# A change to a kernel

A Trainium2 kernel in raw Bass. Each change is traced through the code before it is run; then its result is given, and at the end why.

## The inputs

From the reference program:

~~~python
D_MODEL = 1024
BATCH = 1
SEQ = 256
DEPTH = 2
GRID_W = 64
CTX_LEN = 256
N_HEADS = 8
Q_LORA = 256
KV_LORA = 128
QK_NOPE = 64
QK_ROPE = 32
V_HEAD = 64
ATT_WIDTH = N_HEADS * V_HEAD
ATT_SCALE = (QK_NOPE + QK_ROPE) ** -0.5
ROPE_BASE = 10000.0
Q_BLOCK = 128
FOURIER_WIDTH = 256
POOL_WINDOWS = (2, 4, 8, 16)
POOL_GROUP = 64
POOL_WIDTH = POOL_GROUP * len(POOL_WINDOWS)
N_BRANCH = 3
IN_WIDTH = Q_LORA + KV_LORA + QK_ROPE + FOURIER_WIDTH + POOL_WIDTH + N_BRANCH * D_MODEL
SPLITS = (Q_LORA, Q_LORA + KV_LORA, Q_LORA + KV_LORA + QK_ROPE,
          Q_LORA + KV_LORA + QK_ROPE + FOURIER_WIDTH,
          Q_LORA + KV_LORA + QK_ROPE + FOURIER_WIDTH + POOL_WIDTH)
PEER_HEADS = 8
N_KEYS = 128
N_EXPERTS = N_KEYS * N_KEYS
PEER_QDIM = 256
PEER_TOPK = 16
TOKEN_BLOCK = 128
EPS = 1e-6
DEPTH_2 = 1
HEAD_DIM = 64
ATT_WIDTH_2 = D_MODEL // 2
RWKV_WIDTH = D_MODEL - ATT_WIDTH_2
ATT_HEADS = ATT_WIDTH_2 // HEAD_DIM
RWKV_HEADS = RWKV_WIDTH // HEAD_DIM
AAA_LORA = 64
def setup_inputs(seed=0):
    out = dict(first_inputs(seed))
    for name, value in second_inputs(seed + 1).items():
        if name != "x":
            out[name + "_2"] = value
    return out
def setup_inputs(seed=0):
    import zlib
    import numpy as np
    out = dict(_drawn_inputs(seed))
    spreads = {}
    factors = {'ctx': 3.729,
     'b_mod': 3.685,
     'norm1_g': 5.989,
     'norm2_g': 4.273,
     'b_gate': 8.0,
     'q_norm_g': 8.0,
     'kv_norm_g': 8.0,
     'pool_scale': 7.913,
     'final_g': 2.793,
     'norm1_g_2': 4.937,
     'q_norm_g_2': 8.0,
     'k_norm_g_2': 8.0,
     'w_decay_up_2': 7.856,
     'k_k_2': 5.664,
     'k_a_2': 4.375,
     'lnx_g_2': 8.0,
     'lnx_b_2': 33.274,
     'norm2_g_2': 8.0,
     'peer_w_query_2': 3.573,
     'peer_sub_keys1_2': 3.729,
     'peer_sub_keys2_2': 3.695,
     'peer_u_2': 4.027,
     'peer_v_2': 3.595}
    for name, (base, spread) in spreads.items():
        noise = np.random.default_rng([zlib.crc32(name.encode()), seed]).standard_normal(out[name].shape)
        drawn = base * np.exp(spread * noise) if base else spread * noise
        out[name] = __import__('jax').numpy.asarray(drawn.astype(out[name].dtype))
    for name, factor in factors.items():
        out[name] = (out[name] * factor).astype(out[name].dtype)
    return out
~~~

## The kernel

This version passes the check below. Parts that the changes do not touch are left out, as marked.

~~~python
import math
import numpy as np
import concourse.bass as bass
import concourse.mybir as mybir
from contextlib import ExitStack
F32 = mybir.dt.float32
U32 = mybir.dt.uint32
I32 = mybir.dt.int32
ALU = mybir.AluOpType
ACT = mybir.ActivationFunctionType
AX = mybir.AxisListType.X
M, AD, SU = ALU.mult, ALU.add, ALU.subtract
D = 1024
# ... lines 14 to 17 left out
PATTERNS = ((128, 1), (512, 4), (2048, 16))
def const_tables():
# ... lines 20 to 25 stand in the diff
        return m.reshape(2, 128, -1).transpose(1, 0, 2)
    a = 2.0 * np.pi * ((t[:, None] * t[None, :]) % 256) / 256.0
    c["cos"] = halves(np.cos(a) / 16.0)
# ... lines 29 to 55 left out
        sel[q, i, 32 * q + s] = 1.0
    c["sel"] = sel.transpose(1, 0, 2)
# ... lines 58 to 67 stand in the diff
SLOTS = {"three": [0, 1, 2], "two": [0, 1], "third": [2]}
BRANCH = (("w_oa", 4), ("w_ob", 2), ("w_oc", 2))
ND = NU = 4
GK = 16
LAG = GK + 2
NEXT = 128
# ... lines 74 to 81 left out
        self.i, self.n, self.at, self.ap = i, n, at, ap
class Mem:
    def __init__(self, arena, *ranges):
        self.arena, self.free = arena, [list(r) for r in ranges]
# ... lines 86 to 101 left out
class Walk:
    def __init__(self, e, K):
        self.e, self.K, self.S = e, K, K.S
        self.got, self.put, self.known, self.latest, self.before = {}, {}, {}, None, None
        self.uses = [0] * 8
        self.rings = {k: Ring(v) for k, v in RINGS.items()}
        self.ring = self.rings["wide"]
# ... lines 109 to 111 left out
        self.rows, self.units = 0, 0
        self.base = 0
    def wait_ge(self, sem, value):
        if value > self.known.get(sem.name, 0):
            self.e.wait_ge(sem, value)
            self.known[sem.name] = value
    def next(self, sem, n=1):
        self.got[sem.name] = self.got.get(sem.name, 0) + n
        return sem, self.got[sem.name]
    def inc(self, sem, n=1):
        self.put[sem.name] = self.put.get(sem.name, 0) + n
        self.before, self.latest = self.latest, (sem, self.put[sem.name])
        return sem, n
    def own(self):
        return self.latest
    def follow(self, inc):
        at = self.before if inc else self.latest
        if at:
            self.wait_ge(*at)
    def mark(self, name):
        self.K.marks[name] = self.latest
    def bank(self, ring=None):
        ring = ring or self.ring
        i = ring.ids[ring.turn % len(ring.ids)]
        ring.turn += 1
        self.uses[i] += 1
        return Bank(i, self.uses[i], self.K.psum[:, 512 * i:512 * i + 512])
    def vacant(self, b):
        return self.S.free[b.i], b.n - 1
    def full(self, b):
        return self.S.full[b.i], b.n
    def drained(self, b):
        return self.S.free[b.i], b.n
    def fill(self, b):
        self.before, self.latest = self.latest, (self.S.full[b.i], b.n)
        return self.S.full[b.i], 1
    def drain(self, b):
        self.before, self.latest = self.latest, (self.S.free[b.i], b.n)
        return self.S.free[b.i], 1
    def load(self, parts=1):
        i = self.slot.ids[self.slot.turn % len(self.slot.ids)]
        self.slot.turn += 1
        self.wuse[i] += 1
        self.wfull[i] += 16 * parts
        return Load(i, self.wuse[i], (self.S.w[i], self.wfull[i]), self.K.wbuf[i])
    def row(self):
        n = self.rows
        self.rows += 1
        return n, self.K.rowbuf[n % 4], (self.S.row[n % 4], 16 * (n // 4 + 1))
    def weave(self, front, back, rate, rings=("front", "back"), slots=(None, None), done=()):
        ring, slot = self.ring, self.slot
        done, owed, hold, steps, left = set(done), 0.0, 0, 0, True
# ... lines 164 to 191 left out
        self.ring, self.slot = ring, slot
    def run(self, stage):
        for _ in stage:
            self.units += 1
    def X(self, t):
        return self.K.XR[:, t, :] if t < 2 else self.K.CR[:, t - 2, :]
    def fence(self):
        self.next(self.S.fence_vector)
        self.next(self.S.fence_scalar)
    def settled(self):
        for sem in (self.S.fence_vector, self.S.fence_scalar):
            self.wait_ge(sem, self.got.get(sem.name, 0) or self.put.get(sem.name, 0))
    def until(self, stage, what):
        done = set()
# ... lines 206 to 211 left out
    def units_of(self, n):
        for _ in range(n):
            yield
    def begin(self):
        pass
    def modvec(self, l, at, js):
        yield from self.units_of(len(js))
    def modulate(self, l, g, i0, who, HT):
        yield from self.units_of(4)
# ... lines 221 to 252 left out
    def gather(self, tiles, tables, gelu, rows):
        total = NEXT * len(tiles)
        for s in range(total + LAG):
            yield (tiles[s // NEXT], s % NEXT // 32) if s < total and s % 32 == 0 else None
        self.base += total
    def folded(self, n):
        pass
    def keys_in(self):
# ... lines 261 to 282 stand in the diff
        yield from self.units_of(34)
    def prep(self, bf, d, chunks):
        yield from self.units_of(9)
# ... lines 286 to 293 left out
    def main(self):
        K, A, NB = self.K, self.K.A, self.K.NB
        GR, BG, BCR, GR2 = K.GR, K.BG, K.BCR, K.GR2
# ... lines 297 to 299 left out
        tables, gelu, gelu2 = (A["peer_down"], A["peer_up"]), ACT.Gelu_apprx_tanh, ACT.Gelu
# ... lines 301 to 312 left out
        QT, AFP = m0(8, 256), m0(8, 256)
# ... lines 314 to 343 left out
        pm = area((after_c, NB))
# ... lines 345 to 389 left out
        self.slot, self.ring = self.slots["two"], self.rings["back"]
        queries = self.peer_q(0, 0, pt, HTp, QA)
        done = self.until(queries, (0, 0))
# ... lines 393 to 396 left out
        self.slot, self.ring = self.slots["three"], self.rings["wide"]
# ... lines 398 to 414 left out
        pm = area((BG + 2048, NB))
        QA, pt = pm(16, 256), peer_top(pm)
        self.run(self.modulate(1, A["norm2_g"][1], 3, 0, HTc))
        self.fence()
        self.slot, self.ring = self.slots["two"], self.rings["back"]
# ... lines 420 to 444 stand in the diff
            yield from preps(0)
        def preps(bt):
            for d in range(2):
                yield from self.prep(bt % 2, d, chunks_of(bt, d))
        self.weave(recur_and_first(), self.attend2(), 2.0, rings=("step", "attend"))
# ... lines 450 to 460 left out
        pm = area((BG, NB))
        QA, pt = pm(16, 256), peer_top(pm)
        self.slot, self.ring = self.slots["two"], self.rings["back"]
        queries = self.peer_q(2, 0, pt, K.HT2, QA)
        done = self.until(queries, (0, 0))
# ... lines 466 to 491 left out
class Vector(Walk):
    def tt(self, o, a, b, op, inc=None, free=False):
        if not free:
            self.follow(inc)
        self.e.tensor_tensor(o, a, b, op).then_inc(*(inc or self.inc(self.S.vec)))
    def ts(self, o, a, s1, s2, op0, op1, inc=None, free=False):
        if not free:
            self.follow(inc)
        if s2 is None:
            self.e.tensor_scalar(o, a, s1, None, op0).then_inc(*(inc or self.inc(self.S.vec)))
        else:
            self.e.tensor_scalar(o, a, s1, s2, op0, op1).then_inc(*(inc or self.inc(self.S.vec)))
    def stt(self, o, a, s, b, op0, op1, inc=None, free=False, accum=None):
        if not free:
            self.follow(inc)
        self.e.scalar_tensor_tensor(o, a, s, b, op0, op1, accum_out=accum).then_inc(*(inc or self.inc(self.S.vec)))
    def copy(self, o, a, inc=None):
        self.follow(inc)
        self.e.tensor_copy(o, a).then_inc(*(inc or self.inc(self.S.vec)))
    def red(self, o, a, op, inc=None):
        self.follow(inc)
        self.e.tensor_reduce(o, a, AX, op).then_inc(*(inc or self.inc(self.S.vec)))
    def recip(self, o, a, inc=None):
        self.follow(inc)
        self.e.reciprocal(o, a).then_inc(*(inc or self.inc(self.S.vec)))
    def memset(self, o, v, inc=None):
        self.follow(inc)
        self.e.memset(o, v).then_inc(*(inc or self.inc(self.S.vec)))
    def fence(self):
        self.e.memset(self.K.token_v, 0.0).then_inc(*self.inc(self.S.fence_vector))
        self.wait_ge(*self.next(self.S.fence_scalar))
    def begin(self):
        K, S = self.K, self.S
# ... lines 525 to 527 left out
        self.tt(K.svb, K.svb, K.cv, M, inc=self.inc(S.silu))
        self.wait_ge(*self.next(S.x_in, 16 * 7))
    def modvec(self, l, at, js):
        K, S = self.K, self.S
# ... lines 532 to 544 left out
    def norm_scale(self, o, w):
        S = self.S
        self.wait_ge(*self.next(S.norm_squares))
        self.ts(o, o, 1.0 / w, 1e-6, M, AD, inc=self.inc(S.norm_mean))
        self.wait_ge(*self.next(S.norm_root))
        self.recip(o, o)
    def modulate(self, l, g, i0, who, HT):
        K, S = self.K, self.S
        (n0, gr, g_in), (n1, sc, sc_in), (n2, sh, sh_in) = self.row(), self.row(), self.row()
# ... lines 554 to 578 left out
        K = self.K
# ... lines 580 to 588 left out
        self.tt(x2, r[2], r[0], AD, inc=turned and self.inc(turned))
    def qkv(self, l, t, z, m, QT=None, KT=None, VV=None):
        K, S = self.K, self.S
# ... lines 592 to 631 left out
        K, S = self.K, self.S
        rs, nm, mx = K.small[:, 16:24], K.small[:, 24:32], K.small[:, 32:40]
        PB, PT, at = bufs
# ... lines 635 to 665 left out
        K = self.K
# ... lines 667 to 712 left out
        n0, g, g_in = self.row()
# ... lines 714 to 734 left out
        S = self.S
# ... lines 736 to 743 left out
        e, S, n = self.e, self.S, len(v)
# ... lines 745 to 771 left out
        K, S = self.K, self.S
# ... lines 773 to 813 left out
    def gather(self, tiles, tables, gelu, rows):
        K, S = self.K, self.S
        base, total = self.base, NEXT * len(tiles)
        for s in range(total + LAG):
# ... lines 818 to 834 left out
            if u >= 0:
# ... lines 836 to 844 left out
                if k == 0:
                    if c:
                        self.wait_ge(S.tile_done, c // NEXT)
# ... lines 848 to 855 left out
    def fold(self, t, c, n0, gr, g_in):
        K, S = self.K, self.S
        self.wait_ge(*g_in)
        self.wait_ge(S.up_tensor, c + 1)
        self.tt(K.tpb, K.ap, gr[:, 0:512], M, inc=self.inc(S.sum_read))
        self.tt(self.X(t)[:, 0:512], self.X(t)[:, 0:512], K.tpb, AD)
# ... lines 862 to 908 stand in the diff
        ss, mx, nm, rs = K.small[:, 0:8], K.small[:, 8:16], K.small[:, 16:24], K.small[:, 24:32]
        rows = K.rows2
        for t in range(2):
            for c0, dst, g in ((0, K.QN, "q_norm_g_2"), (512, K.KN, "k_norm_g_2")):
# ... lines 913 to 923 left out
                self.wait_ge(*self.full(b))
                yield
        inner, out = Ring(self.ring.ids[:-1]), Ring(self.ring.ids[-1:])
        def scores(t, h):
# ... lines 928 to 933 left out
            self.wait_ge(*self.full(b))
            self.stt(bi, b.ap[:, 0:256], 0.125, bi, M, AD, inc=self.drain(b))
# ... lines 936 to 944 left out
        for t in range(2):
            ab = self.bank(out)
# ... lines 947 to 956 left out
    def recur(self):
        K, S = self.K, self.S
        rows, s8, s8b = K.rows2, K.small[:, 40:48], K.small[:, 48:56]
# ... lines 960 to 1010 left out
        K, S = self.K, self.S
# ... lines 1012 to 1022 left out
        self.tt(Q, K.ident.unsqueeze(1).to_broadcast([128, 4, 128]), Mt, SU, inc=self.inc(S.inverse0))
# ... lines 1024 to 1050 left out
        self.tt(Q, Q, units4(b.ap), SU, inc=self.drain(b))
# ... lines 1052 to 1055 left out
        self.memset(self.K.ST, 0.0, inc=self.inc(self.S.state))
        yield
    def steps(self, bf, bt):
        K, S = self.K, self.S
        for ci in range(2):
            for d in range(2):
                b = self.bank()
                self.wait_ge(*self.full(b))
                self.tt(K.UE[d], groups(b.ap), K.hbn4, M, inc=self.drain(b))
                yield
            for d in range(2):
                pr, c = slice(64 * d, 64 * d + 64), chunks_of(bt, d)[ci]
                b2, b3 = self.bank(), self.bank()
                self.wait_ge(*self.full(b2))
                self.tt(K.ST[pr, :], K.ST[pr, :], b2.ap[pr, :], AD, inc=self.drain(b2))
                pc = K.PI[pr, c, :, 31 if d == 0 else 0]
                self.tt(heads(K.ST[pr, :]), heads(K.ST[pr, :]), pc.unsqueeze(2).to_broadcast([64, 8, 64]), M, inc=self.inc(S.state))
                self.wait_ge(*self.full(b3))
                self.tt(K.YE[d], groups(b3.ap), K.hb4, M, inc=self.drain(b3))
                yield
    def close(self):
        K, S = self.K, self.S
        s8, rows = K.small[:, 40:48], K.rows2
        for t in range(2):
# ... lines 1080 to 1092 left out
            self.tt(K.S2, K.S2, K.BON[:, t, :], AD)
            self.tt(K.MIX[:, t, 512:1024], K.S2, K.GG[:, t, :], M, inc=self.inc(S.mixed))
            for j in range(2):
# ... lines 1096 to 1101 stand in the diff
        n = len(src)
        for i, (o, x) in enumerate(src):
            ins = self.e.transpose(o, x, self.K.ident)
            if i == n - 1 and fill:
                ins.then_inc(*self.fill(b))
    def fence(self):
        self.wait_ge(*self.next(self.S.fence_vector))
        self.wait_ge(*self.next(self.S.fence_scalar))
# ... lines 1110 to 1112 left out
    def modvec(self, l, at, js):
        K = self.K
        m, c0 = (2, 0) if l < 2 else (1, 2)
        for j in js:
            s = self.load()
            w = s.ap.rearrange("p (k n) -> p k n", n=512)
            b = self.bank()
            self.wait_ge(*s.at)
            self.wait_ge(*self.vacant(b))
            for k in range(8):
                i = self.mm(b.ap[0:m, :], K.svb[:, k, c0:c0 + m], w[:, k, :], k == 0, k == 7)
            i.then_inc(*self.fill(b))
            self.mark(("w", s.i, s.n))
            yield
    def modulate(self, l, g, i0, who, HT):
        K, S = self.K, self.S
        self.row(), self.row(), self.row()
        for n, t in enumerate((2 * who, 2 * who + 1)):
            self.wait_ge(*self.next(S.modulated))
            for j in range(2):
                b = self.bank()
                self.wait_ge(*self.vacant(b))
                self.turn4(b, [(b.ap[:, 128 * i:128 * i + 128], K.H2[:, t, 512 * j + 128 * i:512 * j + 128 * i + 128]) for i in range(4)])
                self.hT = b
                yield
    def block(self, s, n):
        return s.ap[:, 0:8 * n].rearrange("p (k n) -> p k n", n=n)
    def tok_major(self, l, c0, n, dst, HTs):
# ... lines 1141 to 1143 left out
        for i in range(2 * len(HTs)):
            HT = HTs[i // 2]
            b = self.bank()
            self.wait_ge(*self.vacant(b))
            for k in range(8):
                ins = self.mm(b.ap[:, 0:n], HT[:, k, 128 * (i % 2):128 * (i % 2) + 128], w[:, k, 0:n], k == 0, k == 7)
# ... lines 1150 to 1162 left out
        S, sq, n = self.S, self.sq, t % 2
# ... lines 1164 to 1205 left out
    def attend(self, nk, bufs, QT, kvs, AT):
        PB, PT, at = bufs
# ... lines 1208 to 1218 left out
        def values(t, h, bs, ab):
# ... lines 1220 to 1226 left out
            for i in range(nk):
                VV = kvs[i // 2][1]
# ... lines 1229 to 1247 left out
        K, sq = self.K, self.sq
# ... lines 1249 to 1342 left out
        S = self.S
# ... lines 1344 to 1360 left out
    def peer_first(self, l, t, QA, blk):
        K = self.K
# ... lines 1363 to 1365 left out
        for j in range(4):
            hp = 4 * blk + j
            kt = K.KE[:, 128 * (hp % 2):128 * (hp % 2) + 128] if l == 2 else K.KE[:, 128 * hp:128 * hp + 128]
            ins = self.mm(b.ap[:, 128 * j:128 * j + 128], QA[:, hp, 128 * i:128 * i + 128], kt, True, True)
        ins.then_inc(*self.fill(b))
        yield
        for _ in range(5):
# ... lines 1373 to 1375 left out
        for _ in range(ha, hb, 4):
            for _ in range(5):
                yield
        for _ in range(6):
# ... lines 1380 to 1385 left out
    def gather(self, tiles, tables, gelu, rows):
        K, S = self.K, self.S
        base, total = self.base, NEXT * len(tiles)
        for s in range(total + LAG):
# ... lines 1390 to 1392 left out
            if u >= 0:
# ... lines 1394 to 1397 left out
                if k == 0 and c:
                    self.wait_ge(S.sum_read, c // NEXT)
                self.mm(K.ap, K.dg[c % 4], K.us[c % NU][:, 0:512], k == 0, k == NEXT - 1).then_inc(*self.inc(S.up_tensor))
# ... lines 1401 to 1427 stand in the diff
        for t in range(2):
            for dst in (K.QN, K.KN):
# ... lines 1430 to 1435 left out
        self.wait_ge(*self.drained(b))
        inner, out = Ring(self.ring.ids[:-1]), Ring(self.ring.ids[-1:])
        def scores(t, h):
            b = self.bank(inner)
            self.wait_ge(*self.vacant(b))
            self.mm(b.ap[:, 0:256], K.QT2[0:64, h, 128 * t:128 * t + 128], K.KT2[0:64, h, :], True, True).then_inc(*self.fill(b))
# ... lines 1442 to 1444 left out
        def values(t, h, ab):
# ... lines 1446 to 1451 left out
            self.wait_ge(*self.drained(b))
            for i in range(2):
                ins = self.mm(ab.ap[:, 64 * h:64 * h + 64], K.PT2[h % 2][:, 128 * i:128 * i + 128], K.Z2[:, i, 1024 + 64 * h:1088 + 64 * h], i == 0, i == 1)
            if h == 7:
                ins.then_inc(*self.fill(ab))
            yield
        for t in range(2):
            ab = self.bank(out)
# ... lines 1460 to 1467 left out
        K, S = self.K, self.S
# ... lines 1469 to 1510 left out
        K, S = self.K, self.S
# ... lines 1512 to 1522 left out
        def prod(l, r, rows=slice(0, 128)):
# ... lines 1524 to 1576 left out
        prod(K.AR, Q, rows=pr)
# ... lines 1578 to 1584 left out
        K, S = self.K, self.S
# ... lines 1586 to 1627 left out
        K, S = self.K, self.S
# ... lines 1629 to 1635 left out
class Scalar(Walk):
    def act(self, o, i, f, inc=None, scale=1.0, bias=0.0, accum=None, free=False):
# ... lines 1638 to 1640 left out
    def evict(self, b, o, i, scale=1.0):
        self.wait_ge(*self.full(b))
        self.act(o, i, ACT.Copy, scale=scale, inc=self.drain(b))
    def fence(self):
        K, S = self.K, self.S
        self.act(K.token_s, K.token_s2, ACT.Copy, inc=self.inc(S.fence_scalar))
        self.wait_ge(*self.next(S.fence_vector))
    def take_row(self, src, stored=False):
        n, buf, there = self.row()
        if n >= 4:
            self.wait_ge(*self.K.marks["row", n - 4])
        if stored:
            for i in range(2):
                self.wait_ge(self.S.mod_out[i], self.put[self.S.mod_out[i].name])
        latest = self.latest
        self.e.dma_start(buf, src.partition_broadcast(128)).then_inc(*self.inc(self.S.row[n % 4], 16))
        self.latest = latest
        return n, buf, there
    def take_mod(self, l, who, i):
        return self.take_row(self.K.modd[2 * l + who, 1024 * i:1024 * i + 1024], True)
    def begin(self):
        K, S = self.K, self.S
# ... lines 1663 to 1670 left out
        self.act(K.svb, K.cv, ACT.Sigmoid, inc=self.inc(S.silu_sig))
        self.wait_ge(*self.next(S.x_in, 16 * 7))
    def modvec(self, l, at, js):
        K, S = self.K, self.S
        m = 2 if l < 2 else 1
        for j in js:
            md = K.arena[0:m, at + 1024 + 512 * (j % 2):at + 1536 + 512 * (j % 2)]
            b = self.bank()
            self.wait_ge(*self.drained(b))
            latest = self.latest
            self.e.dma_start(K.modd[2 * l:2 * l + m, 512 * j:512 * j + 512], md).then_inc(*self.inc(S.mod_out[j % 2], 16))
            self.latest = latest
            yield
    def norm_scale(self, x, o, junk):
        S = self.S
        self.act(junk, x, ACT.Square, accum=o, inc=self.inc(S.norm_squares))
        self.wait_ge(*self.next(S.norm_mean))
        self.act(o, o, ACT.Sqrt, inc=self.inc(S.norm_root))
    def modulate(self, l, g, i0, who, HT):
        K, S = self.K, self.S
        self.take_row(g)
        self.take_mod(l, who, i0 + 1)
        self.take_mod(l, who, i0)
        for n, t in enumerate((2 * who, 2 * who + 1)):
            self.norm_scale(self.X(t), K.small[:, t:t + 1], K.H2[:, t, :])
            for j in range(2):
                b = self.bank()
                self.evict(b, HT[:, 4 * j:4 * j + 4, 128 * n:128 * n + 128], b.ap.rearrange("p (i n) -> p i n", n=128))
                yield
# ... lines 1700 to 1709 left out
        K, n = self.K, t % 2
# ... lines 1711 to 1732 left out
        K, S = self.K, self.S
        rs, nm = K.small[:, 16:24], K.small[:, 24:32]
        PB, PT, at = bufs
# ... lines 1736 to 1777 left out
        K = self.K
# ... lines 1779 to 1817 left out
        for _ in range(6):
            yield
    def peer_pick(self, t, ha, hb):
        K, S = self.K, self.S
        for _ in range(1 + 5 * len(range(ha, hb, 4)) + 6):
# ... lines 1823 to 1825 left out
        self.act(gt, gt, ACT.Exp, inc=self.inc(S.gate_exp))
# ... lines 1827 to 1831 left out
    def gather(self, tiles, tables, gelu, rows):
        K, S = self.K, self.S
        base, total = self.base, NEXT * len(tiles)
        for s in range(total + LAG):
# ... lines 1836 to 1856 left out
            u = s - LAG
            if u >= 0 and u % NEXT == NEXT - GK:
                self.take_mod(*rows[u // NEXT])
# ... lines 1860 to 1881 stand in the diff
        ss, nm, rs = K.small[:, 0:8], K.small[:, 16:24], K.small[:, 24:32]
        for t in range(2):
            for tr in (K.QT2, K.KT2):
# ... lines 1885 to 1904 left out
        for t in range(2):
            ab = self.bank(out)
# ... lines 1907 to 1911 left out
            self.wait_ge(*self.drained(ab))
            yield
    def recur(self):
        K, S = self.K, self.S
# ... lines 1916 to 1956 left out
        K = self.K
# ... lines 1958 to 2004 left out
        K, S = self.K, self.S
# ... lines 2006 to 2013 left out
class Pool(Walk):
    def gather(self, tiles, tables, gelu, rows):
        K, S = self.K, self.S
# ... lines 2017 to 2035 left out
                self.fetch(K.us[c % NU], up, K.EI[:, tiles[n], k:k + 1], S.up_in[c % NU])
        self.base += total
# ... lines 2038 to 2059 stand in the diff
            self.wait_ge(*self.K.marks["w", s.i, s.n - 1])
        if s.i == 2 and self.base:
            self.wait_ge(self.S.down, self.base)
        self.e.dma_start(f(s.ap), src).then_inc(self.S.w[s.i], 16)
    def block(self, src, c0, n):
        self.fetch(self.load(), lambda a: a[:, 0:8 * n].rearrange("p (k n) -> p k n", n=n), src[:, c0:c0 + n].rearrange("(k p) n -> p k n", p=128))
    def begin(self):
        K, S = self.K, self.S
        self.e.dma_start(K.K0, K.A["k0"]).then_inc(S.const_in, 16)
        self.e.dma_start(K.cv, K.A["cvec"].rearrange("p (k n) -> p k n", n=3)).then_inc(S.const_in, 16)
    def modvec(self, l, at, js):
        K, A, S = self.K, self.K.A, self.S
# ... lines 2072 to 2076 left out
        for j in js:
            cs = slice(512 * j, 512 * j + 512)
            if j > 1:
                self.wait_ge(*K.marks["bias", l, j - 2])
            self.e.dma_start(K.arena[0:m, at + 512 * (j % 2):at + 512 * (j % 2) + 512],
                             biases[0, cs].partition_broadcast(m)).then_inc(S.bias_in[j % 2], 16)
# ... lines 2083 to 2087 left out
    def small_weights(self, l):
        A = self.K.A
# ... lines 2090 to 2093 left out
    def gates(self, l, srcs, MX, gs, ty, HT):
        A = self.K.A
# ... lines 2096 to 2119 left out
    def keys_in(self):
        self.settled()
        self.e.dma_start(self.K.KE, self.K.A["keysT"][1]).then_inc(self.S.keys_in, 16)
    def second_consts(self):
# ... lines 2124 to 2151 stand in the diff
                src = src.rearrange("h n -> (h n)")
# ... lines 2153 to 2158 stand in the diff
        self.e.dma_start(K.LW[:, 4, :], A["g_up_2"][0]).then_inc(S.rows_in, 16)
    def store(self):
        K, S = self.K, self.S
        for t in range(2):
            self.wait_ge(S.tile_done, 7 + t)
# ... lines 2164 to 2170 stand in the diff
class Sems:
    pass
def memory(nc, ctx, K):
    K.NB = NB = 53200
    K.arena = arena = ctx.enter_context(nc.sbuf_tensor("arena", [128, NB], F32))
    K.psum = ctx.enter_context(nc.psum_tensor("ps", [128, 4096], F32))
    K.modd = nc.dram_tensor("mod_scratch", (5, 6144), F32, kind="Internal").ap()
# ... lines 2178 to 2185 stand in the diff
    K.token_s = K.small[:, 61:62]
    K.cv, K.svb, K.cols2 = keep(8, 3), keep(8, 3), keep(2, 29)
    K.KE = keep(2048)
    KCR = here()
    keep(4104)
    WR = here()
    K.wbuf = [keep(4096) for _ in range(2)]
    K.BCR = BCR = here()
    K.rowbuf = [keep(D) for _ in range(4)]
    H2R = here()
    K.H2 = keep(4, D)
    K.EI, K.GT = keep(4, 128, dt=I32), keep(4, 128)
    K.GR = GR = here()
    K.BG, K.GR2 = GR + 9728, GR + 4096
    K.wbuf.append(arena[:, GR:GR + 4096])
    gm = Mem(arena, (GR, K.BG))
    K.ds, K.us = [gm(D) for _ in range(ND)], [gm(D) for _ in range(NU)]
    K.dg, K.AA, K.AW = [gm(128) for _ in range(4)], [gm(128) for _ in range(2)], [gm(128) for _ in range(2)]
    K.tpb = gm(512)
    K.HP, K.ap, K.av = K.psum[:, 0:1024], K.psum[:, 1024:1536], K.psum[:, 1536:2048]
    K.routed_at = [(0, 32, 64), (0,), (0, 32, 64), (0,)]
# ... lines 2207 to 2212 left out
    K.KC, c = consts(GROUP1)
    K.kcos, K.ksin = (c[k].rearrange("p (k n) -> p k n", n=256) for k in ("cos", "sin"))
    K.kpool = c["pool"].rearrange("p (g k n) -> p g k n", g=4, k=2)
    K.krc, K.krs = (c[k].rearrange("p (t a e) -> p t a e", t=2, a=2) for k in ("rcos", "rsin"))
    K.K2, c = consts(GROUP2)
    K.dist, K.lcnt = (c[k].rearrange("p (k n) -> p k n", n=256) for k in ("dist", "lcnt"))
# ... lines 2219 to 2250 stand in the diff
    K.LK, K.AR = early(4, 128), early(4, 64)
    K.PD = [batch(early), batch(late)]
    K.TA = [early(4, 128), late(4, 128)]
    K.ST = late(512)
    K.UE, K.YE = [late(2, 4, 64) for _ in range(2)], [late(2, 4, 64) for _ in range(2)]
    K.S1, K.S2 = late(512), late(512)
def semaphores(nc, ctx):
    S = Sems()
    one = lambda name: ctx.enter_context(nc.semaphore(name))
    several = lambda name, n: [one(f"{name}{i}") for i in range(n)]
    S.vec, S.act = one("vec"), one("act")
    S.fence_vector, S.fence_scalar = one("fence_vector"), one("fence_scalar")
    S.const_in, S.silu_sig, S.silu, S.x_in = one("const_in"), one("silu_sig"), one("silu"), one("x_in")
# ... lines 2264 to 2268 left out
    S.row_in_psum, S.down, S.activated, S.weighted = one("row_in_psum"), one("down"), one("activated"), one("weighted")
    S.down_in, S.up_in = several("down_in", ND), several("up_in", NU)
# ... lines 2271 to 2278 stand in the diff
    S.summed0, S.summed1, S.var_mean, S.var_root, S.mixed = one("summed0"), one("summed1"), one("var_mean"), one("var_root"), one("mixed")
    S.out = one("out")
    return S
def program(nc, A, out, dbg):
    with ExitStack() as ctx:
# ... lines 2284 to 2287 left out
        block = ctx.enter_context(nc.Block())
        @block.vector
        def _(eng):
            Vector(eng, K).main()
        @block.tensor
        def _(eng):
            Tensor(eng, K).main()
        @block.scalar
        def _(eng):
            Scalar(eng, K).main()
        @block.gpsimd
        def _(eng):
            Pool(eng, K).main()
        @block.sync
        def _(eng):
# ... lines 2303 to 2325 left out
def build(nc, arrays, debug=None):
    A = {k: nc.dram_tensor("in_" + k, a.shape, mybir.dt.from_np(a.dtype), kind="ExternalInput").ap()
# ... lines 2328 to 2341 left out
~~~

## The check

Each version is built for the chip and then run in the instruction-level simulator with its race detector on. The run must end, and the outputs must be finite and agree with the reference within bounds. A version can fail by a data race, a semaphore race, a deadlock, NaN or inf, wrong values, a read of memory that it has not written, or a refusal by the build. The simulator fills memory that was never written with NaN and refuses most reads of bytes that still belong to an earlier tile.

## Change 1, to the kernel above

~~~diff
--- before.py
+++ after.py
@@ -20,6 +20,7 @@
     t = np.arange(256)
     i = np.arange(128)
     c = {}
+    c["zeros"] = np.zeros((128, 64))
     c["ident"] = np.eye(128)
     c["iota"] = np.tile(np.arange(16.0), (128, 1))
     def halves(m):
@@ -58,10 +59,10 @@
     c["selT"] = sel.transpose(2, 0, 1)
     c["hblk"] = np.concatenate([h[:, None] == np.arange(4)[None, :]] * 2, 1) * np.array([1.0] * 4 + [-1.0] * 4)
     return {k: np.ascontiguousarray(v.reshape(128, -1), dtype=np.float32) for k, v in c.items()}
-GROUP0 = ("ident", "iota")
+GROUP0 = ("zeros", "ident", "iota")
 GROUP1 = ("cos", "sin", "pool", "rcos", "rsin")
 GROUP2 = ("dist", "lcnt", "tri", "msk", "sel", "selT", "hblk")
-WIDTH = {"ident": 128, "iota": 16, "cos": 512, "sin": 512, "pool": 2048, "rcos": 32, "rsin": 32,
+WIDTH = {"zeros": 64, "ident": 128, "iota": 16, "cos": 512, "sin": 512, "pool": 2048, "rcos": 32, "rsin": 32,
          "dist": 512, "lcnt": 512, "tri": 512, "msk": 1024, "sel": 512, "selT": 512, "hblk": 8}
 RINGS = {"wide": [0, 1, 2, 3, 4, 5, 6, 7], "front": [0, 1, 2, 3], "back": [4, 5, 6, 7],
          "attend": [3, 4, 5, 6], "prep": [3, 4, 5], "step": [0, 1, 2]}
@@ -261,22 +262,24 @@
         pass
     def keys_there(self):
         pass
-    def end_norm(self):
+    def second_consts(self):
         pass
-    def second_consts(self):
+    def second_there(self):
         pass
     def second_keys(self):
         pass
-    def second_begins(self):
+    def second_mu(self):
         pass
-    def second_edges(self):
+    def second_vectors(self):
         pass
+    def second_norm(self, t):
+        yield from self.units_of(4)
+    def z_block(self, t, j):
+        yield from self.units_of(2)
+    def shift(self, j):
+        yield
     def second_rows(self):
         pass
-    def z_blocks(self):
-        yield
-    def token_shift(self):
-        yield
     def attend2(self):
         yield from self.units_of(4 + 2 * (9 * 6 - 5))
     def recur(self):
@@ -420,25 +423,34 @@
         self.keys_there()
         queries = self.peer_q(1, 0, pt, HTc, QA)
         done = self.until(queries, (0, 0))
-        def queries_then_mod(queries):
+        blocks = (3, 4, 5, 6, 0, 1, 2)
+        def queries_then_second(queries):
             yield from queries
             yield from self.peer_topk(1, 1, pt, QA)
             self.fence()
+            self.second_keys()
             yield from self.modvec(2, pm.free[0][0], range(12))
-        self.weave(self.gather([0, 1], tables, gelu, [(1, 0, 5), (1, 0, 5)]), queries_then_mod(queries), RATE1, done=done)
+            self.fence()
+            self.second_mu()
+            yield ("after", NEXT + LAG + 2)
+            self.folded(5)
+            self.second_vectors()
+            yield from self.second_norm(0)
+            for j in blocks:
+                yield from self.z_block(0, j)
+        self.second_consts()
+        self.weave(self.gather([0, 1], tables, gelu, [(1, 0, 5), (1, 0, 5)]), queries_then_second(queries), RATE1, done=done)
         self.folded(6)
         self.fence()
         self.slot, self.ring = self.slots["three"], self.rings["wide"]
-        self.end_norm()
+        self.run(self.second_norm(1))
+        self.second_rows()
+        for n, j in enumerate(blocks):
+            self.run(self.z_block(1, j))
+            if 1 <= n <= 4:
+                self.run(self.shift(blocks[n - 1]))
         self.fence()
-        self.second_begins()
-        self.second_consts()
-        self.second_edges()
-        self.run(self.modulate(2, A["norm1_g_2"][0], 0, 0, K.HT2))
-        self.run(self.z_blocks())
-        self.run(self.token_shift())
-        self.fence()
-        self.second_rows()
+        self.second_there()
         def recur_and_first():
             yield from self.recur()
             self.fence()
@@ -862,47 +874,57 @@
         self.tt(K.tpb, K.av, gr[:, 512:1024], M)
         self.tt(self.X(t)[:, 512:1024], self.X(t)[:, 512:1024], K.tpb, AD, inc=self.inc(S.tile_done))
         self.mark(("row", n0))
-    def second_begins(self):
-        self.memset(self.K.token_v, 0.0)
-        self.mark("second_begins")
-    def second_rows(self):
+    def second_there(self):
         self.wait_ge(*self.next(self.S.second_in, 32))
         self.wait_ge(*self.next(self.S.rows_in, 16 * 14))
-    def end_norm(self):
-        K, S = self.K, self.S
-        n0, fg, f_in = self.row()
-        self.wait_ge(*f_in)
+    def second_vectors(self):
+        K, S = self.K, self.S
+        self.held = (n0, self.gr, g_in), (n1, sc, sc_in), (n2, self.sh, sh_in) = self.row(), self.row(), self.row()
+        self.wait_ge(*g_in)
+        self.wait_ge(*sc_in)
+        self.stt(self.gr, sc, 1.0, self.gr, AD, M)
+        self.mark(("row", n1))
+        self.wait_ge(*sh_in)
+        self.wait_ge(*self.next(S.mu_in, 32))
+        self.tt(K.STAY, K.MU[:, 0, :], K.MU[:, 1, :], AD)
+        self.ts(K.STAY, K.STAY, -1.0, 1.0, M, AD)
+        self.wait_ge(*self.next(S.final_in, 16))
+    def second_norm(self, t):
+        K, S = self.K, self.S
+        x, h, rs = K.XR[:, t, :], K.H2[:, t, :], K.small[:, t:t + 1]
+        self.norm_scale(rs, D)
+        self.stt(x, x, rs, K.final_g, M, M, inc=self.inc(S.final_x))
+        yield
+        self.norm_scale(rs, D)
+        self.stt(h, x, rs, self.gr, M, M)
+        self.tt(h, h, self.sh, AD, inc=self.inc(S.modulated))
+        yield
+        for j in range(2):
+            self.bank()
+            yield
+        if t:
+            self.mark(("row", self.held[0][0]))
+            self.mark(("row", self.held[2][0]))
+            self.mark("second_normed")
+    def z_block(self, t, j):
+        self.load()
+        self.bank()
+        yield
+        yield
+    def shift(self, j):
+        K = self.K
+        n, o = (512, 512 * j) if j < 6 else (256, 3072)
+        r = slice(o - 1536, o - 1536 + n)
+        banks = [self.bank() for _ in range(4)]
+        self.wait_ge(*self.full(banks[3]))
         for t in range(2):
-            self.norm_scale(K.small[:, t:t + 1], D)
-            self.stt(K.XR[:, t, :], K.XR[:, t, :], K.small[:, t:t + 1], fg, M, M)
-        self.mark(("row", n0))
-    def z_blocks(self):
-        K, S = self.K, self.S
-        for j in range(3, 7):
-            n = 512 if j < 6 else 256
-            self.load()
-            for i in range(2):
-                b = self.bank()
-                if i == 0:
-                    self.wait_ge(*self.full(b))
-                    self.copy(K.Z2[:, i, 512 * j:512 * j + n], b.ap[:, 0:n], inc=self.drain(b))
-        self.mark("z_vector")
-        for j in range(3):
-            self.load()
-            for i in range(2):
-                self.bank()
-        yield
-    def token_shift(self):
-        K, S = self.K, self.S
-        self.wait_ge(*self.next(S.mu_in, 32))
-        self.wait_ge(*self.next(S.shift_in, 16 * 6))
-        for t in range(2):
-            z = K.Z2[:, t, 1536:3328]
-            self.tt(K.ZP[:, t, :], K.ZP[:, t, :], z, SU)
-            self.tt(K.ZP[:, t, :], K.ZP[:, t, :], K.MU[:, 0, :], M, inc=self.inc(S.toward_before))
-            self.wait_ge(*self.next(S.toward_after))
-            self.tt(z, z, K.ZP[:, t, :], AD)
-            self.tt(z, z, K.ZN[:, t, :], AD)
+            z, a, c = K.Z2[:, t, o:o + n], K.QN[:, 0:n], K.KN[:, 0:n]
+            bp, bn = banks[2 * t], banks[2 * t + 1]
+            self.tt(a, bp.ap[:, 0:n], K.MU[:, 0, r], M, inc=self.drain(bp))
+            self.tt(c, bn.ap[:, 0:n], K.MU[:, 1, r], M, inc=self.drain(bn))
+            self.tt(a, a, c, AD)
+            self.tt(z, z, K.STAY[:, r], M)
+            self.tt(z, z, a, AD)
         yield
     def attend2(self):
         K, S = self.K, self.S
@@ -1096,6 +1118,7 @@
                 self.bank()
             yield
 class Tensor(Walk):
+    zs = {}
     def mm(self, o, l, r, start, stop):
         return self.e.matmul(o, l, r, start=start, stop=stop)
     def turn4(self, b, src, fill=True):
@@ -1401,27 +1424,57 @@
         self.base += total
     def keys_there(self):
         self.wait_ge(*self.next(self.S.keys_in, 16))
-    def second_rows(self):
+    def second_there(self):
         self.wait_ge(*self.next(self.S.second_in, 32))
         self.wait_ge(*self.next(self.S.rows_in, 16 * 14))
-    def end_norm(self):
-        self.row()
-    def z_blocks(self):
+    def second_vectors(self):
+        for _ in range(3):
+            self.row()
+    def second_norm(self, t):
+        K, S = self.K, self.S
+        yield
+        yield
+        self.wait_ge(*self.next(S.modulated))
+        for j in range(2):
+            b = self.bank()
+            self.wait_ge(*self.vacant(b))
+            self.turn4(b, [(b.ap[:, 128 * i:128 * i + 128], K.H2[:, t, 512 * j + 128 * i:512 * j + 128 * i + 128]) for i in range(4)])
+            self.hT = b
+            yield
+    def z_block(self, t, j):
         K = self.K
+        n = 512 if j < 6 else 256
+        s = self.load()
+        w = self.block(s, n)
+        b = self.bank()
+        self.wait_ge(*s.at)
+        self.wait_ge(*self.vacant(b))
         self.wait_ge(*self.drained(self.hT))
-        for j in (3, 4, 5, 6, 0, 1, 2):
-            n = 512 if j < 6 else 256
-            s = self.load()
-            w = self.block(s, n)
-            self.wait_ge(*s.at)
-            for i in range(2):
-                b = self.bank()
-                self.wait_ge(*self.vacant(b))
-                for k in range(8):
-                    ins = self.mm(b.ap[:, 0:n], K.HT2[:, k, 128 * i:128 * i + 128], w[:, k, 0:n], k == 0, k == 7)
-                ins.then_inc(*self.fill(b))
-                if i == 1:
-                    self.mark(("w", s.i, s.n))
+        for k in range(8):
+            ins = self.mm(b.ap[:, 0:n], K.HT2[:, k, 128 * t:128 * t + 128], w[:, k, 0:n], k == 0, k == 7)
+            if k == 3:
+                yield
+        ins.then_inc(*self.fill(b))
+        self.mark(("w", s.i, s.n))
+        self.zs[t, j] = b
+        yield
+    def shift(self, j):
+        K = self.K
+        n, o = (512, 512 * j) if j < 6 else (256, 3072)
+        self.wait_ge(*self.drained(self.zs[1, j]))
+        for t in range(2):
+            z, other = K.Z2[:, t, o:o + n], K.Z2[:, 1 - t, o:o + n]
+            bp, bn = self.bank(), self.bank()
+            self.wait_ge(*self.vacant(bp))
+            ins = self.mm(bp.ap[:, 0:n], K.before, z, True, t == 0)
+            if t == 1:
+                ins = self.mm(bp.ap[0:1, 0:n], K.last_to_first, other, False, True)
+            ins.then_inc(*self.fill(bp))
+            self.wait_ge(*self.vacant(bn))
+            ins = self.mm(bn.ap[:, 0:n], K.after, z, True, t == 1)
+            if t == 0:
+                ins = self.mm(bn.ap[64:128, 0:n], K.first_to_last, other, False, True)
+            ins.then_inc(*self.fill(bn))
         yield
     def attend2(self):
         K, S = self.K, self.S
@@ -1860,22 +1913,36 @@
         self.base += total
     def folded(self, n):
         self.wait_ge(self.S.tile_done, n)
-    def end_norm(self):
-        K = self.K
-        self.take_row(K.A["final_g"])
-        for t in range(2):
-            self.norm_scale(K.XR[:, t, :], K.small[:, t:t + 1], K.H2[:, t, :])
-    def z_blocks(self):
-        K = self.K
-        for j in (3, 4, 5, 6, 0, 1, 2):
-            n = 512 if j < 6 else 256
-            self.load()
-            for i in range(2):
-                b = self.bank()
-                if i == 1 or j < 3:
-                    self.evict(b, K.Z2[:, i, 512 * j:512 * j + n], b.ap[:, 0:n])
-            if j == 6:
-                self.mark("z_scalar")
+    def second_vectors(self):
+        K, S = self.K, self.S
+        self.take_row(K.A["norm1_g_2"][0])
+        self.take_mod(2, 0, 1)
+        self.take_mod(2, 0, 0)
+        latest = self.latest
+        self.e.dma_start(K.final_g, K.A["final_g"].partition_broadcast(128)).then_inc(*self.inc(S.final_in, 16))
+        self.latest = latest
+    def second_norm(self, t):
+        K, S = self.K, self.S
+        x, h, rs = K.XR[:, t, :], K.H2[:, t, :], K.small[:, t:t + 1]
+        self.norm_scale(x, rs, h)
+        yield
+        self.wait_ge(*self.next(S.final_x))
+        self.norm_scale(x, rs, h)
+        yield
+        for j in range(2):
+            b = self.bank()
+            self.evict(b, K.HT2[:, 4 * j:4 * j + 4, 128 * t:128 * t + 128], b.ap.rearrange("p (i n) -> p i n", n=128))
+            yield
+    def z_block(self, t, j):
+        n = 512 if j < 6 else 256
+        self.load()
+        b = self.bank()
+        yield
+        self.evict(b, self.K.Z2[:, t, 512 * j:512 * j + n], b.ap[:, 0:n])
+        yield
+    def shift(self, j):
+        for _ in range(4):
+            self.bank()
         yield
     def attend2(self):
         K, S = self.K, self.S
@@ -2038,22 +2105,6 @@
     def fetch(self, o, table, idx, there):
         self.e.indirect_dma_start(out=o, out_offset=None, in_=table,
                                   in_offset=bass.IndirectOffsetOnAxis(ap=idx.bitcast(U32), axis=0)).then_inc(there, 16)
-    def second_edges(self):
-        K, S = self.K, self.S
-        self.wait_ge(*K.marks["second_begins"])
-        self.e.memset(K.ZP[0:1, 0, :], 0.0).then_inc(*self.inc(S.edges))
-        self.e.memset(K.ZN[:, 1, :], 0.0).then_inc(*self.inc(S.edges))
-    def token_shift(self):
-        K, S = self.K, self.S
-        self.wait_ge(*self.next(S.mu_in, 32))
-        self.wait_ge(*self.next(S.shift_in, 16 * 6))
-        for t in range(2):
-            zn = K.ZN[:, t, :]
-            self.wait_ge(*self.own())
-            self.e.tensor_tensor(zn, zn, K.Z2[:, t, 1536:3328], SU).then_inc(*self.inc(S.edges))
-            self.wait_ge(*self.own())
-            self.e.tensor_tensor(zn, zn, K.MU[:, 1, :], M).then_inc(*self.inc(S.toward_after))
-        yield
 class Sync(Walk):
     def fetch(self, s, f, src):
         if s.n > 1:
@@ -2124,28 +2175,14 @@
         K, A, S = self.K, self.K.A, self.S
         self.settled()
         self.e.dma_start(K.K2, A["k2"]).then_inc(S.second_in, 16)
-        self.e.dma_start(K.KE[:, 0:256], A["keysT_2"]).then_inc(S.second_in, 16)
+    def second_keys(self):
+        self.settled()
+        self.e.dma_start(self.K.KE[:, 0:256], self.K.A["keysT_2"]).then_inc(self.S.second_in, 16)
+    def second_mu(self):
+        K, A, S = self.K, self.K.A, self.S
+        self.settled()
         for i, name in enumerate(("mu_prev_2", "mu_next_2")):
             self.e.dma_start(K.MU[:, i, :], A[name][0].partition_broadcast(128)).then_inc(S.mu_in, 16)
-    def z_blocks(self):
-        K, S = self.K, self.S
-        for j in range(3, 7):
-            self.block(K.A["w_in_2"][0], 512 * j, 512 if j < 6 else 256)
-        self.wait_ge(S.edges, 2)
-        self.wait_ge(*K.marks["z_vector"])
-        self.wait_ge(*K.marks["z_scalar"])
-        R = slice(1536, 3328)
-        for t in range(2):
-            self.e.dma_start(K.ZP[1:128, t, :], K.Z2[0:127, t, R]).then_inc(S.shift_in, 16)
-            self.e.dma_start(K.ZN[0:127, t, :], K.Z2[1:128, t, R]).then_inc(S.shift_in, 16)
-        self.e.dma_start(K.ZP[0:1, 1, :], K.Z2[127:128, 0, R]).then_inc(S.shift_in, 16)
-        self.e.dma_start(K.ZN[127:128, 0, :], K.Z2[0:1, 1, R]).then_inc(S.shift_in, 16)
-        for j in range(3):
-            self.block(K.A["w_in_2"][0], 512 * j, 512)
-        yield
-    def second_rows(self):
-        K, A, S = self.K, self.K.A, self.S
-        self.settled()
         for name, o in K.rows2.items():
             src = A[name][0]
             if name == "r_k_2":
@@ -2153,6 +2190,13 @@
             elif o.shape[1] == 1024:
                 src = src.rearrange("a n -> (a n)")
             self.e.dma_start(o, src.partition_broadcast(128)).then_inc(S.rows_in, 16)
+    def z_block(self, t, j):
+        self.block(self.K.A["w_in_2"][0], 512 * j, 512 if j < 6 else 256)
+        yield
+        yield
+    def second_rows(self):
+        K, A, S = self.K, self.K.A, self.S
+        self.wait_ge(*K.marks["second_normed"])
         for d in range(2):
             self.e.dma_start(K.LW[0:64, d, :], A["w_decay_up_2"][0, d]).then_inc(S.rows_in, 16)
             self.e.dma_start(K.LW[0:64, 2 + d, :], A["a_gate_up_2"][0, d]).then_inc(S.rows_in, 16)
@@ -2164,7 +2208,7 @@
             self.e.dma_start(K.out[0, 128 * t:128 * t + 128, :], K.XR[:, t, :]).then_inc(S.out, 16)
         self.wait_ge(S.out, 32)
 RATE0 = lambda s: 1.5 if s < 250 else 0.35
-RATE1 = lambda s: 0.5
+RATE1 = lambda s: 0.8 if s < 146 else 0.25
 RATE2 = lambda s: 0.6
 class Kit:
     pass
@@ -2178,8 +2222,10 @@
     keep = Mem(arena, (0, NB))
     here = lambda: keep.free[0][0]
     K.XR, K.CR = keep(2, D), keep(2, D)
-    K.K0 = keep(144)
-    K.ident, K.iota = K.K0[:, 0:128], K.K0[:, 128:144]
+    K.K0 = keep(208)
+    K.ident, K.iota = K.K0[:, 64:192], K.K0[:, 192:208]
+    K.before, K.after = K.K0[:, 63:191], K.K0[:, 65:193]
+    K.last_to_first, K.first_to_last = K.K0[:, 191:192], K.K0[:, 1:65]
     K.small = keep(64)
     K.token_v, K.token_s, K.token_s2 = (K.small[0:1, 60 + i:61 + i] for i in range(3))
     K.token_s2 = K.small[:, 62:63]
@@ -2219,32 +2265,34 @@
     K.tri, K.msk, K.sel, K.selT = (c[k].rearrange("p (k n) -> p k n", n=128) for k in ("tri", "msk", "sel", "selT"))
     K.hb4, K.hbn4 = (c["hblk"][:, i:i + 4].unsqueeze(1).unsqueeze(3).to_broadcast([128, 2, 4, 64]) for i in (0, 4))
     K.HT2 = Mem(arena, (2048, 4096))(8, 256)
-    zm = Mem(arena, (GR + 4096, NB))
-    K.Z2 = zm(2, 3328)
-    p1 = zm.free[0][0]
-    K.ZP, K.ZN, K.MU = zm(2, 1792), zm(2, 1792), zm(2, 1792)
-    K.MIX = K.H2[:, 2:4, :]
-    rest = Mem(arena, (p1, NB))
+    zb, rb = K.BG, K.BG + 6656
+    K.Z2 = Mem(arena, (zb, rb))(2, 3328)
+    rows = Mem(arena, (rb, NB))
     K.rows2 = {}
     for name, n in (("lnx_g_2", 512), ("lnx_b_2", 512), ("k_k_2", 512), ("k_a_2", 512), ("r_k_2", 512),
                     ("w_decay0_2", 1024), ("a_gate0_2", 1024), ("q_norm_g_2", 64), ("k_norm_g_2", 64)):
-        K.rows2[name] = rest(n)
+        K.rows2[name] = rows(n)
+    mb = rows.free[0][0]
+    K.MU = rows(2, 1792)
+    K.STAY = K.KE[:, 256:2048]
+    K.final_g = K.H2[:, 2, :]
+    K.MIX = K.H2[:, 2:4, :]
     bcm = Mem(arena, (BCR, H2R))
     K.LW, K.QN, K.KN, K.BI = bcm(5, 512), bcm(512), bcm(512), bcm(2, 256)
     wr = [arena[:, WR + 2048 * i:WR + 2048 * i + 2048] for i in range(4)] + [arena[:, GR + 2048 * i:GR + 2048 * i + 2048] for i in range(2)]
     K.AL, K.BE, K.KA, K.RO, K.PI = (w.rearrange("p (c h s) -> p c h s", c=8, h=8) for w in wr[:5])
     K.GG, K.BON = (w.rearrange("p (t n) -> p t n", n=512) for w in (wr[5][:, 0:1024], wr[5][:, 1024:2048]))
     K.QT2 = arena[:, 2048:4096].rearrange("p (h n) -> p h n", n=256)
-    p2 = rest.free[0][0]
-    K.KT2 = rest(8, 256)
-    p3 = rest.free[0][0]
-    K.LT, K.LTT = rest(256), rest(3, 128)
+    ab = GR + 4096
+    keys = Mem(arena, (ab, ab + 3072))
+    K.KT2 = keys(8, 256)
+    K.PB2, K.PT2 = [keys(256) for _ in range(2)], [keys(256) for _ in range(2)]
+    rest = Mem(arena, (ab + 3072, K.BG), (mb, NB))
     K.E_, K.A_, K.KKA, K.KD = ([rest(512) for _ in range(2)] for _ in range(4))
     K.KK, K.T1, K.T2 = rest(512), rest(512), rest(512)
-    K.PB2, K.PT2 = [rest(256) for _ in range(2)], [rest(256) for _ in range(2)]
-    zc = GR + 4096
-    early = Mem(arena, (BCR, BCR + 2560), (p1 + 1024, p1 + 4608), (p3, p3 + 6272))
-    late = Mem(arena, (2048, 4096), (BCR + 2560, H2R), (zc, zc + 2560), (zc + 3328, zc + 3328 + 2560), (p2, p2 + 2048), (p3 + 6272, NB))
+    K.LT, K.LTT = rest(256), rest(3, 128)
+    early = Mem(arena, (BCR, BCR + 2560), (rb + 1024, rb + 4608), (ab + 3072, K.BG), (mb, NB))
+    late = Mem(arena, (2048, 4096), (BCR + 2560, H2R), (zb, zb + 2560), (zb + 3328, zb + 3328 + 2560), (ab, ab + 3072))
     def batch(mem):
         return [dict(rb=mem(4, 128), rk=mem(4, 128), tl=mem(4, 128), br=mem(4, 64), kr=mem(4, 64), ve=mem(4, 256)) for _ in range(2)]
     K.TMP = [early(4, 128) for _ in range(9)]
@@ -2271,8 +2319,7 @@
     S.diagonal, S.up_vector, S.up_tensor = one("diagonal"), one("up_vector"), one("up_tensor")
     S.sum_read, S.tile_done, S.keys_in = one("sum_read"), one("tile_done"), one("keys_in")
     S.full, S.free = several("full", 8), several("free", 8)
-    S.mu_in, S.shift_in, S.second_in, S.rows_in, S.edges = one("mu_in"), one("shift_in"), one("second_in"), one("rows_in"), one("edges")
-    S.toward_before, S.toward_after = one("toward_before"), one("toward_after")
+    S.mu_in, S.second_in, S.rows_in, S.final_in, S.final_x = one("mu_in"), one("second_in"), one("rows_in"), one("final_in"), one("final_x")
     S.qk_mean, S.qk_root, S.qk_normed, S.prob2 = one("qk_mean"), one("qk_root"), one("qk_normed"), one("prob2")
     S.lora_in, S.decayed, S.gate_a, S.kk_square, S.kk_root = one("lora_in"), one("decayed"), one("gate_a"), one("kk_square"), one("kk_root")
     S.keys_made, S.bonus, S.inverse0, S.state = one("keys_made"), one("bonus"), one("inverse0"), one("state")
~~~

### Trace

**1. The diff in order.**
- Tables: `zeros` (64 columns) goes in front of `ident` in `K0`, 144 to 208 floats.
- Walk stubs: `second_there`, `second_mu`, `second_vectors`, `second_norm`, `z_block` and `shift` replace the old stages.
- `main`: K2 is loaded before the weave. Keys, MU, rows, `second_norm(0)` and seven `z_block(0, j)` run beside the gather, then tile 1 and four shifts.
- Vector: `held` rows, `STAY`, double norm, shift arithmetic from PSUM.
- Tensor: split z matmuls, shift matmuls. Scalar: `final_g` DMA, all Z2 evictions. Pool: shift work removed.
- Sync: `second_keys`, `second_mu` (2 MU and 9 row DMAs), per-tile loads, LW.
- Memory: Z2 to BG, rows and MU behind it, KT2/PB2/PT2 to GR+4096. Semaphores: `final_in` and `final_x` added, `shift_in`, `edges`, `toward_*` removed.

**2. Shift matrices.** `ident` is K0[64:192] and `iota` is K0[192:208]. `K.before` = K0[:, 63:191], so column m is identity column m-1 and column 0 is zero: out[m] = z[m-1]. `K.after` = K0[:, 65:193]; its column 127 is K0[:, 192], the first iota column, `np.arange(16.0)[0]` = 0. `last_to_first` is column 191, identity column 127, and adds row 127 of tile 0 to partition 0 for t=1. `first_to_last` = K0[:, 1:65]; its last column is identity column 0, so partition 127 receives row 0 of tile 1 for t=0. Outputs start at partitions 0 and 64, legal column tiles. The Trainium skill (PSUM) states that a matmul without the first flag adds where the bit is set. The first matmul covers all 128 partitions, so the correction accumulates.

**3. Shift arithmetic and order.** Tensor waits `self.drained(self.zs[1, j])`; Scalar evicted tile 0 of that j earlier in its FIFO. Vector waits `self.full(banks[3])`, the last group, and matmuls complete in program order, so all reads of both tiles precede `self.tt(z, z, K.STAY[:, r], M)`. STAY = 1 - MU0 - MU1 matches z + mu0(before-z) + mu1(after-z). Every walker takes four banks. Slices: j=3 gives r 0:512, j=6 gives 1536:1792. The arithmetic and the order close.

**4. Offsets.** XR, CR 4096; K0 4304; small 4368; cv, svb, cols2 4474; KE 6522; KCR + 4104 = 10626 = WR; wbuf 18818 = BCR; rowbuf 22914 = H2R; H2 27010; EI, GT 28034 = GR. BG = 37762. Z2 is 37762 to 44418, rb = 44418; rows2 take 2560+2048+128 = 4736, so mb = 49154; MU ends at 52738, below 53200. `rest`: 2560 + 4046 floats against 4096+1536+640 = 6272; five 512s fill the first range and 3712 go in the second. `early`: 12032 needed of 12750, and a first-fit walk places all of it. `late`: 10240 needed of 2048+1536+2560+2560+3072 = 11776. `keys`: 3072 exactly. The printed allocations fit; areas inside left-out `peer_top` lose only 64 floats.

**5. Weave units.** `second_norm` yields four times on Vector, Tensor and Scalar; `z_block` twice on each, Sync included. Back work uses banks 4 to 7, gather 0 to 3. `yield ("after", NEXT + LAG + 2)` holds until step 148; tile 0's last u=127 is step 145. Scalar's `folded(5)` therefore waits on a fold that should already be queued, although the exact Vector fold step is left out.

**6. Row buffers.** Scalar takes a gather row at u=112 (s=130) and u=240 (s=258); `second_vectors` takes three at or after 148. Rows a, b, c, d, e use four buffers; e reuses a's, guarded by `marks["row", n - 4]`. LW overwrites row buffers only after `second_normed`, when Vector has folded tile 1 and read `gr` and `sh`. Closed.

**7. H2, HT2, final_g.** Scalar's first write of H2[:,0] follows tile_done 5, after tile 0's gather. HT2 lies in CR, not a target of `gather([0, 1])`. `final_g` is H2[:,2], and `final_in` is waited before its first read. `final_x` orders the second Square after the scaled x. `hT` is drained before the z matmuls.

**8. Counts.** `second_in`: 16 + 16 = 32. `rows_in`: 9 rows + 4 LW + `g_up_2` = 14. `mu_in` 32. All are full totals.

**9. Memory reused by `second_mu`.** Is everything using (rb, mb+3584) = 44418 to 52738 finished when Sync writes there? Just before it runs `self.modvec(2, pm.free[0][0], range(12))` then `self.fence()`. Call the base X. Scalar issues `self.e.dma_start(K.modd[...], md).then_inc(*self.inc(S.mod_out[j % 2], 16))` reading arena[0:1, X+1024...] for j=10 and X+1536... for j=11. pm starts at BG+2048 = 39810 and QA takes 4096, so X >= 43906. The staging must end by NB, so X+2048 <= 53200. Then j=10's 512 floats start between 44930 and 52176, always inside 44418 to 52738. Overlap on partition 0 is certain with a row or MU destination, each broadcast to 128 partitions.

**10. What orders them?** Scalar's fence is `self.act(K.token_s, ...)` incrementing `fence_scalar`; it waits on no `mod_out`. Vector's fence adds only a memset and the exchange. Sync's `settled` waits on those two semaphores and issues the MU and row DMAs. A DMA is asynchronous: the Trainium skill (DMA) states that its completion semaphore is the ordering an author has, and nothing orders DMAs across the 16 engines. No printed line between j=10/11 and `second_mu` waits for their `mod_out`.

**11. Could another wait cover it?** `take_row(..., stored=True)` waits on `mod_out`, but in the gather only at s=130 and 258, while the fence runs on the unit right after modvec's last yield. It helps only if s=130 falls in that one gap. The `take_mod` in `second_vectors` comes after `second_mu`. In the earlier flow MU and rows were written only after the whole gather and another fence, past s=258. Vector's `modvec` body is left out; it needs a `mod_out` wait to reuse each half, yet a closing wait for the last two is not shown.

**12. Weighing.** Space, banks, rows and counts close. The fault met first is the early MU and row load over modvec's staging while its last two stores to `modd` may still be reading. It rests on overlap forced by arithmetic and a fence that omits DMA completion; the unseen Vector lines leave some doubt. The forecast is a data race.

Verdict before the run: it fails with a data race (chance of passing: 40 in 100).

### Result

The version failed with a data race.

~~~text
RaceCondition: Single-core race (core 0)
WRITE(arena) without proper synchronization with prior op READ(arena) that updates mod_out0 to 288, but this WRITE only waited on mod_out0 >= 272. Both are SDMA packets (numbered per (queue, engine) ring, over the whole run, in the order their producers registered them): prior is packets on HWDGE queue of Activation (qActDynamicHW) engines 0 (#70 on engine 0); current is packets on HWDGE queue of SP (qSPDynamicHW) engines 0,1,2,3,4,5,6,7,8,9,10,11,12,13,14,15 (#255 on engine 0): different DMA queues, and nothing but a waited semaphore orders packets across queues. Remedy: wait the earlier DMA' [cut]
Prior Instruction I-21596 : ACT DMACopy wait:S[free4]>=97 out=[dt.float32@mod_scratch_set+29696:[[512, 1], [1, 512]]] in=[dt.float32@arena_set+49042:[[53200, 1], [1, 512]]] queue=qActDynamicHW mode=Copy oob_is_err=True cce_op=AluOpType.bypass single_packet=False ant_dge_precooked=True  update:S[mod_out0]+=16
Current Instruction I-32835 :  SP DMACopy wait:S[fence_scalar]>=31 out=[dt.float32@arena_set+49154:[[53200, 128], [1, 1792]]] in=[dt.float32@in_mu_prev_2_set:[[0, 128], [1, 1792]]] queue=qSPDynamicHW mode=Copy oob_is_err=True cce_op=AluOpType.bypass single_packet=False ant_dge_precooked=True  update:S[mu_in]+=16
~~~

## Why change 1 failed

Another version passed the same check. Against the failing version (the hunks that bear on the fault; 6 others are left out):

~~~diff
--- before.py
+++ after.py
@@ -429,7 +429,7 @@
             yield from self.peer_topk(1, 1, pt, QA)
             self.fence()
             self.second_keys()
-            yield from self.modvec(2, pm.free[0][0], range(12))
+            yield from self.modvec(2, K.H2R + 2048, range(12))
             self.fence()
             self.second_mu()
             yield ("after", NEXT + LAG + 2)
@@ -2238,7 +2240,7 @@
     K.wbuf = [keep(4096) for _ in range(2)]
     K.BCR = BCR = here()
     K.rowbuf = [keep(D) for _ in range(4)]
-    H2R = here()
+    K.H2R = H2R = here()
     K.H2 = keep(4, D)
     K.EI, K.GT = keep(4, 128, dt=I32), keep(4, 128)
     K.GR = GR = here()
~~~

`modvec(2, pm.free[0][0], range(12))` stages in arena words that the new early `second_mu` overwrites. The stored read starts at 49042 = at + 1024, so at = 48018. Its target 29696 = 4·6144 + 512·10 makes it j=10. It covers 49042 to 49554 on partition 0. `K.MU[:, 0, :]` starts at mb = 49154 and covers 1792 words, so 400 words overlap.

That store is the 18th on `mod_out0` (six even j in each of three layers), hence 288. The SP write had seen only 272, likely through Vector's reuse of the half, whose lines are left out. Between them stands only `self.fence()`, where Scalar increments `fence_scalar` without waiting for `mod_out`.

The deciding rule comes from the message and the Trainium skill's DMA page: only a waited completion semaphore orders DMAs across queues. A chip could be harmed too, since the store could send mu values into `modd`.

The repair exposes `K.H2R` and stages there at +2048, the last 2048 words of H2, away from MU and rows. The later `final_g` DMA, which as printed lands on that area's bias halves (H2[:, 2]) and not on the stored words (H2[:, 3]), follows `take_mod`, which waits for both `mod_out` totals. This cures the race. In the kernel before the change MU was loaded after the weave, whose `take_mod` waits preceded later Scalar fences.

The trace in hindsight. The forecast was right. Steps 9 and 10 decided it: the recounted layout gives mb = 49154, exactly the address in the message, and step 9's range for the j=10 half holds the real 49042.

Step 11 is too narrow in "It helps only if s=130 falls in that one gap": the wait at s=258 would serve as well if it fell there, and for `mod_out0` alone the gap opens at j=10's issue, a unit earlier.

Steps 11 and 12 left Vector's unseen `modvec` lines open; the 272 settles that no closing wait reached SP. Step 4's "areas inside left-out `peer_top` lose only 64 floats" rests on left-out lines, and step 5 leaves the fold step unseen. Step 3's "Every walker takes four banks" is true of Vector, Tensor and Scalar only; Sync and Pool run the stub `shift`, which takes none, without harm here.

To carry over. When a load is moved earlier onto memory that a DMA store reads as staging, check that the fence before it includes that store's completion semaphore; a fence of compute instructions says nothing about a DMA still reading.
